# A change to a kernel

A Trainium2 kernel in Tile. Each change is traced through the code before it is run; then its result is given, and at the end why.

## The inputs

From the reference program:

~~~python
D_MODEL = 2048
BATCH = 1
SEQ = 256
DEPTH = 1
N_BRANCH = 4
BRANCH_W = 512
ML_HEADS = 4
ML_DQK = 64
ML_DV = 128
ML_CHUNK = 128
ML_CONV = 3
ATT_WINDOW = (128, 512, 2048)
ATT_DIL = (1, 4, 16)
ATT_NGROUP = 3
ATT_HEADS = 8
ATT_DH = 64
ATT_W = ATT_NGROUP * ATT_HEADS * ATT_DH
SG_CHUNK = 128
SG_GROUPS = 4
SG_DG = BRANCH_W // SG_GROUPS
POOL_WINDOWS = (2, 4, 8, 16)
POOL_DG = BRANCH_W // len(POOL_WINDOWS)
N_EGROUPS = 4
EXP_PER_GROUP = 8
N_EXPERTS = N_EGROUPS * EXP_PER_GROUP
TOP_K = 2
D_EXPERT = 512
MOE_BLOCK = 128
ALPHA = (2.0 * DEPTH) ** 0.25
BETA = (8.0 * DEPTH) ** -0.25
LN_EPS = 1e-5
NEG = -1e30
IN_SIZES = (ML_HEADS * ML_DQK, ML_HEADS * ML_DQK, ML_HEADS * ML_DV, ML_HEADS * ML_DV, 2 * 2 * ML_HEADS,
            ATT_W, ATT_W, ATT_W, BRANCH_W, BRANCH_W, BRANCH_W)
D_IN = sum(IN_SIZES)
IN_SPLITS = tuple(int(c) for c in np.cumsum(IN_SIZES)[:-1])
kernel_name = "hybrid_bidir_mlstm_dilattn_sgmlp_pool_hmoe"
_first_inputs = setup_inputs
~~~

The reference program's inputs, by name, type and shape:

~~~text
x: float32 [1, 256, 2048]
w_in: float32 [1, 2048, 7696]
ml_conv_w: float32 [1, 3, 512]
ml_gate_b: float32 [1, 2, 2, 4]
ml_norm_w: float32 [1, 512]
sg_ln_g: float32 [1, 512]
sg_ln_b: float32 [1, 512]
sg_w: float32 [1, 4, 128, 128]
sg_b: float32 [1, 4, 128]
pool_w: float32 [1, 4, 128, 128]
pool_scale: float32 [1, 512]
w_gate: float32 [1, 2048, 8192]
b_gate: float32 [1, 8192]
w_branch: float32 [1, 4, 512, 2048]
w_out: float32 [1, 2048, 2048]
ln1_g: float32 [1, 2048]
ln1_b: float32 [1, 2048]
w_router_group: float32 [1, 2048, 4]
b_router_group: float32 [1, 4]
w_router_expert: float32 [1, 2048, 32]
b_router_expert: float32 [1, 32]
w_exp_gate: float32 [1, 32, 2048, 512]
w_exp_up: float32 [1, 32, 2048, 512]
w_exp_down: float32 [1, 32, 512, 2048]
ln2_g: float32 [1, 2048]
ln2_b: float32 [1, 2048]
~~~

## The kernel

This version passes the check below. Parts that the changes do not touch are left out, as marked.

~~~python
from contextlib import ExitStack
import concourse.bass as bass
import concourse.tile as tile
from concourse import mybir
from concourse.bass import ds
from concourse.masks import make_identity
from concourse._compat import with_exitstack
F32 = mybir.dt.float32
F32R = mybir.dt.float32r
I32 = mybir.dt.int32
AF = mybir.ActivationFunctionType
OP = mybir.AluOpType
AX = mybir.AxisListType.X
PSUM = bass.MemoryType.PSUM
P = 128
T = 256
D = 2048
KT = D // P
NB = 4
NE = 32
CAP = 64
DE = 512
ALPHA = 2.0 ** 0.25
EPS = 1e-5
NEG = -1e30
# ... lines 26 to 31 stand in the diff
    V, S, G, PE = nc.vector, nc.scalar, nc.gpsimd, nc.tensor
# ... lines 33 to 41 stand in the diff
        return big.tile([P, 4096], dt, tag=tag, name=name)
    def sm(name):
# ... lines 44 to 49 stand in the diff
    G.memset(ones, 1.0)
    upper = glob.tile([P, P], F32, name="upper")
    G.memset(upper, 1.0)
    G.affine_select(upper, upper, pattern=[[1, P]], compare_op=OP.is_gt, fill=0.0, base=0, channel_multiplier=-1)
    rows = glob.tile([84, P], F32, name="rows")
    nc.sync.dma_start(rows[0:64], a["b_gate"].rearrange("(m p) -> m p", p=P))
    nc.sync.dma_start(rows[64:68], a["ml_norm_w"].rearrange("(m p) -> m p", p=P))
    nc.sync.dma_start(rows[68:72], a["pool_scale"].rearrange("(m p) -> m p", p=P))
    nc.sync.dma_start(rows[72:84], a["ml_conv_w"].rearrange("j (m p) -> (j m) p", p=P))
    cols = glob.tile([P, 84], F32, name="cols")
    pt = sm("pt_cols")
    PE.transpose(pt[:, :84], rows, ident[:84, :84])
    V.tensor_copy(cols, pt[:, :84])
    bgate = cols[:, 0:64]
    mlnw = cols[:, 64:68]
    plsc = cols[:, 68:72]
    convw = cols[:, 72:84]
    xh = big_tile("b1", F32R, "xh").rearrange("p (k t) -> p k t", k=KT)
    xl = big_tile("b2", F32R, "xl").rearrange("p (k t) -> p k t", k=KT)
# ... lines 69 to 75 stand in the diff
    def load_split(view, k0, c0, w):
        r = rawp.tile([P, KC, w], F32, tag="raw", name="wraw")
        nc.sync.dma_start(r, view[:, k0:k0 + KC, c0:c0 + w])
        h = splp.tile([P, KC, w], F32R, tag="hi", name="whi")
# ... lines 80 to 90 stand in the diff
                for k in range(KC):
                    kk = k0 + k
                    for i, (wt, x) in enumerate(((h, rh), (h, rl), (l, rh))):
                        PE.matmul(o, wt[:, k, b:b + P], x[:, kk, :],
                                  start=(kk == 0 and i == 0 and (m % 2 == 0)), stop=(kk == nk - 1 and i == 2),
                                  skip_group_check=True)
        return (ps, ps5) if ps5 is not None else ps
    def dense_N(view, nk, c0, rh, rl):
        ps = acc2("ps_n")
        for k0 in range(0, nk, KC):
            h, l = load_split(view, k0, c0, 512)
            for th in range(2):
                o = ps[:, th * 512:(th + 1) * 512]
                for k in range(KC):
                    kk = k0 + k
                    t = slice(th * P, (th + 1) * P)
                    for i, (x, wt) in enumerate(((rh, h), (rh, l), (rl, h))):
                        PE.matmul(o, x[:, kk, t], wt[:, k, :], start=(kk == 0 and i == 0),
                                  stop=(kk == nk - 1 and i == 2))
        return ps
    win = a["w_in"].rearrange("(p k) c -> p k c", p=P)
    wgv = a["w_gate"].rearrange("(p k) c -> p k c", p=P)
# ... lines 113 to 119 stand in the diff
        qk = m5[:, 1032:2056].rearrange("p (m t) -> p m t", m=4)
        vaug = m5[:, 2056:3088].rearrange("p (s h d) -> p s h d", s=2, h=4)
        so = m6[:, 0:1024].rearrange("p (m t) -> p m t", m=4)
# ... lines 123 to 129 stand in the diff
            V.tensor_scalar(qk[:, m], qkp[:, m, 0:256], convw[:, m:m + 1], None, op0=OP.mult)
            for j in (1, 2):
                V.scalar_tensor_tensor(qk[:, m], qkp[:, m, j:j + 256], convw[:, 4 * j + m:4 * j + m + 1], qk[:, m],
                                       op0=OP.mult, op1=OP.add)
        S.activation(m5[:, 1032:2056], m5[:, 1032:2056], AF.Silu)
        V.tensor_scalar(m5[:, 1032:1544], m5[:, 1032:1544], 0.125, None, op0=OP.mult)
        ps = dense_N(win, KT, MV, xh, xl)
        V.memset(vaug[:, :, :, 128:129], 1.0)
        for s in range(2):
            S.activation(vaug[:, s, :, 0:128], ps[:, s * 512:(s + 1) * 512].rearrange("p (h d) -> p h d", h=4), AF.Copy)
        ps, ps5 = dense_T(win, KT, MO, (0, 128, 256, 384, 400), xh, xl, w=528)
        S.activation(m6[:, 0:1024], ps, AF.Sigmoid)
        gs = mix.tile([P, T], F32, name="gs")
        V.tensor_copy(gs[96:128], ps5[96:128, :T])
        NR = 64
        rt = lambda n: mix.tile([NR, T], F32, tag=n, name=n)
        zi, zf = rt("zi"), rt("zf")
        gb = mix.tile([NR, 2], F32, name="gb")
        for t in (zi, zf, gb):
            G.memset(t, 0.0)
        for d in range(2):
            for j, z in enumerate((zi, zf)):
                nc.gpsimd.dma_start(z[32 * d:32 * d + 4], gs[112 + 8 * d + 4 * j:116 + 8 * d + 4 * j])
                nc.gpsimd.dma_start(gb[32 * d:32 * d + 4, j:j + 1], a["ml_gate_b"][d, j].rearrange("(h o) -> h o", o=1))
        V.tensor_scalar(zi, zi, gb[:, 0:1], None, op0=OP.add)
        V.tensor_scalar(zf, zf, gb[:, 1:2], None, op0=OP.add)
        e, w, y, den = rt("e"), rt("w"), rt("y"), rt("den")
        V.scalar_tensor_tensor(e, zf, -1.0, zf, op0=OP.mult, op1=OP.max)
        S.activation(e, e, AF.Exp, scale=-1.0)
        V.tensor_scalar(w, e, 1.0, None, op0=OP.add)
        S.activation(y, w, AF.Ln)
        V.tensor_scalar(w, w, 1.0, None, op0=OP.subtract)
        V.tensor_scalar(den, w, 0.0, None, op0=OP.is_equal)
        V.tensor_tensor(w, w, den, op=OP.add)
        V.tensor_tensor(y, y, den, op=OP.add)
        V.reciprocal(w, w)
        V.tensor_tensor(y, y, w, op=OP.mult)
        V.tensor_tensor(y, y, e, op=OP.mult)
        lf = den
        V.scalar_tensor_tensor(lf, zf, 0.0, y, op0=OP.min, op1=OP.subtract)
        fl2, zi2 = rt("fl2"), rt("zi2")
        for dst, src in ((fl2, lf), (zi2, zi)):
            V.tensor_copy(dst[0:32], src[0:32])
            V.tensor_copy(dst[32:64], src[32:64, ::-1])
        on = rt("on")
        G.memset(on, 1.0)
        bc = rt("w")
        V.tensor_tensor_scan(bc, on, fl2, 0.0, op0=OP.mult, op1=OP.add)
        aa = zi2
        V.tensor_tensor(aa, zi2, bc, op=OP.subtract)
        mm = rt("y")
        V.tensor_tensor_scan(mm, aa, aa, 0.0, op0=OP.max, op1=OP.max)
        flr = rt("e")
        V.tensor_tensor(flr, bc, mm, op=OP.add)
        S.activation(flr, flr, AF.Exp, scale=-1.0)
        arow, nmrow, frow = rt("zi"), rt("zf"), rt("den")
        for dst, src, sc in ((arow, aa, 1.0), (nmrow, mm, -1.0), (frow, flr, 1.0)):
            V.tensor_scalar(dst[0:32], src[0:32], sc, None, op0=OP.mult)
            V.tensor_scalar(dst[32:64], src[32:64, ::-1], sc, None, op0=OP.mult)
        acol = mix.tile([P, 2, NR], F32, name="acol")
        fcol = mix.tile([P, 2, NR], F32, name="fcol")
        for dst, src in ((acol, arow), (fcol, frow)):
            pt = sm("pt_rows")
            for s in range(2):
                PE.transpose(pt[:, s * NR:(s + 1) * NR], src[:, s * P:(s + 1) * P], ident[:NR, :NR])
            V.tensor_copy(dst.rearrange("p s r -> p (s r)"), pt[:, :2 * NR])
        stat = mix.tile([P, 8, 6], F32, name="stat")
        mv = mix.tile([P, 8, 2], F32, name="mv")
        for h in range(4):
            pr = slice(64 * (h % 2), 64 * (h % 2) + 64)
# ... lines 200 to 205 left out
            for d in range(2):
# ... lines 207 to 209 left out
                pT = {}
# ... lines 211 to 222 left out
                for t in range(2):
                    src = [s for s in range(2) if (s <= t if d == 0 else s >= t)]
# ... lines 225 to 242 left out
        epsc = glob.tile([P, 1], F32, name="epsc")
# ... lines 244 to 247 left out
        for h in range(4):
            pt = sm("pt_h")
# ... lines 250 to 255 left out
            V.scalar_tensor_tensor(yt, pt[:, :T], mlnw[:, h:h + 1], so[:, h], op0=OP.mult, op1=OP.mult)
            split(yh[:, 0, h], yl[:, 0, h], yt)
        u = m6[:, 2048:3072].rearrange("p (m t) -> p m t", m=4)
        ps = dense_T(win, KT, SU, (0, 128, 256, 384), xh, xl)
        S.activation(m6[:, 2048:3072], ps, AF.Gelu_apprx_tanh)
        sgw = mix.tile([P, 4, P], F32, name="sgw")
        nc.gpsimd.dma_start(sgw, a["sg_wT"])
        brow = mix.tile([1, 512], F32, name="brow")
        lng = mix.tile([P, 512], F32, name="lng")
        lnb = mix.tile([P, 512], F32, name="lnb")
        bsb = mix.tile([P, 512], F32, name="bsb")
        for dst, nm in ((lng, "sg_ln_g"), (lnb, "sg_ln_b"), (bsb, "sg_b")):
            r = mix.tile([1, 512], F32, tag="brow", name="brow")
            nc.gpsimd.dma_start(r, a[nm].rearrange("(o c) -> o c", o=1))
            G.partition_broadcast(dst, r)
        ps = dense_N(win, KT, SV, xh, xl)
        v = m6[:, 3072:4096].rearrange("p (s c) -> p s c", s=2)
        S.activation(m6[:, 3072:4096], ps, AF.Gelu_apprx_tanh)
        sstat = mix.tile([P, 2, 6], F32, name="sstat")
        smv = mix.tile([P, 2, 2], F32, name="smv")
        srs = mix.tile([P, 2], F32, name="srs")
        for c in range(2):
            V.bn_stats(sstat[:, c], v[:, c])
            V.bn_aggr(smv[:, c], sstat[:, c])
        S.activation(srs, smv[:, :, 1], AF.Sqrt, bias=epsc)
        V.reciprocal(srs, srs)
        for c in range(2):
            V.tensor_scalar(v[:, c], v[:, c], smv[:, c, 0:1], srs[:, c:c + 1], op0=OP.subtract, op1=OP.mult)
            V.tensor_tensor(v[:, c], v[:, c], lng, op=OP.mult)
            V.tensor_tensor(v[:, c], v[:, c], lnb, op=OP.add)
        for g in range(4):
            pm = sm("ps_mix")
            for c in range(2):
                PE.matmul(pm[:, c * P:(c + 1) * P], v[:, c, g * P:(g + 1) * P], sgw[:, g], start=True, stop=True)
            yt = mix.tile([P, T], F32, tag="yt", name="yt", bufs=2)
            for c in range(2):
                V.tensor_tensor(yt[:, c * P:(c + 1) * P], pm[:, c * P:(c + 1) * P], bsb[:, g * P:(g + 1) * P], op=OP.add)
            V.tensor_tensor(yt, yt, u[:, g], op=OP.mult)
            split(yh[:, 2, g], yl[:, 2, g], yt)
        pw = mix.tile([P, 4, P], F32, name="pw")
        nc.gpsimd.dma_start(pw, a["pool_w"].rearrange("g c d -> c g d"))
        ti = mix.tile([P, T], F32, name="ti")
        G.iota(ti, pattern=[[1, T]], base=0, channel_multiplier=0, allow_small_or_imprecise_dtypes=True)
        pp = mix.tile([P, 4, 272], F32, name="pp")
        G.memset(pp, 0.0)
        ps = dense_T(win, KT, PP, (0, 128, 256, 384), xh, xl)
        S.activation(pp[:, :, 8:264], ps.rearrange("p (m t) -> p m t", m=4), AF.Copy)
        for g in range(4):
            h = 1 << g
            cnt = mix.tile([P, T], F32, tag="cnt", name="cnt", bufs=2)
            ct = mix.tile([P, T], F32, tag="ct", name="ct", bufs=2)
            V.tensor_scalar(cnt, ti, float(h), float(T), op0=OP.add, op1=OP.min)
            V.tensor_scalar(ct, ti, float(h), 0.0, op0=OP.subtract, op1=OP.max)
            V.tensor_tensor(cnt, cnt, ct, op=OP.subtract)
            V.reciprocal(cnt, cnt)
            src, n = pp[:, g], 272
            w = 1
            while w < 2 * h:
                n -= w
                nx = mix.tile([P, 272], F32, tag="win", name="win", bufs=2)
                V.tensor_tensor(nx[:, :n], src[:, :n], src[:, w:w + n], op=OP.add)
                src, w = nx, 2 * w
            dd = mix.tile([P, T], F32, tag="dd", name="dd", bufs=2)
            V.tensor_tensor(dd, src[:, 8 - h:8 - h + T], cnt, op=OP.mult)
            V.tensor_tensor(dd, dd, pp[:, g, 8:264], op=OP.subtract)
            po = sm("ps_pool")
            PE.matmul(po[:, :T], pw[:, g], dd, start=True, stop=True)
# ... lines 323 to 329 stand in the diff
        jrow = att.tile([P, T], F32, name="jrow")
        G.iota(jrow.rearrange(perm_o, **pk), pattern=[[1, 4], [4, 4], [16, 16]], base=0, channel_multiplier=0,
               allow_small_or_imprecise_dtypes=True)
        nd = att.tile([P, 2, 512], F32, name="nd")
        pt = sm("pt_j")
        for s in range(2):
            PE.transpose(pt[:, s * P:(s + 1) * P], jrow[:, s * P:(s + 1) * P], ident)
# ... lines 337 to 354 stand in the diff
                                       op0=OP.mult, op1=OP.add)
        qa = big_tile("b5", F32, "qa").rearrange("p (m t) -> p m t", m=16)
        ka = big_tile("b6", F32, "ka").rearrange("p (m t) -> p m t", m=16)
        va = att.tile([P, 3, 2, 512], F32, name="va")
        for g in range(3):
            ps = dense_T(win, KT, AV + 512 * g, (0, 128, 256, 384), xh, xl)
            vT = att.tile([P, 4, T], F32, tag="vT", name="vT")
            for m in range(4):
                S.activation(vT[:, m].rearrange(perm_o, **pk), ps[:, m * T:(m + 1) * T].rearrange(perm_i, **pk), AF.Copy)
            for s in range(2):
                pt = sm("pt_v")
                for m in range(4):
                    PE.transpose(pt[:, m * P:(m + 1) * P], vT[:, m, s * P:(s + 1) * P], ident)
                S.activation(va[:, g, s], pt, AF.Copy)
            ps = dense_T(win, KT, AK + 512 * g, (0, 128, 256, 384), xh, xl)
            for m in range(4):
                V.tensor_copy(ka[:, 4 * g + m].rearrange(perm_o, **pk), ps[:, m * T:(m + 1) * T].rearrange(perm_i, **pk))
            ps = dense_T(win, KT, AQ + 512 * g, (0, 128, 256, 384), xh, xl)
            for m in range(4):
                S.activation(qa[:, 4 * g + m].rearrange(perm_o, **pk), ps[:, m * T:(m + 1) * T].rearrange(perm_i, **pk),
                             AF.Copy, scale=0.125)
        for hp in range(4):
            pso = sm("ps_o")
            for h in (2 * hp, 2 * hp + 1):
                pr = slice(64 * (h % 2), 64 * (h % 2) + 64)
                for s in range(2):
                    own = slice(s * P, (s + 1) * P)
                    pss = sm("ps_att")
                    for g, (o, n) in enumerate(((0, T), (T, P), (T + P, P))):
                        PE.matmul(pss[:, o:o + n], qa[pr, 4 * g + hp, own], ka[pr, 4 * g + hp, slice(0, T) if g == 0 else own],
                                  start=True, stop=True)
                    sc = att.tile([P, 512], F32, tag="sc", name="sc", bufs=2)
                    V.scalar_tensor_tensor(sc, nd[:, s], 2.0 ** (-(h + 1) / 3.0), pss, op0=OP.mult, op1=OP.add)
                    st = att.tile([P, 4], F32, tag="st", name="st", bufs=4)
                    V.tensor_reduce(st[:, 0:1], sc, axis=AX, op=OP.max, negate=True)
                    S.activation(sc, sc, AF.Exp, bias=st[:, 0:1], accum_out=st[:, 1:2])
                    V.reciprocal(st[:, 2:3], st[:, 1:2])
                    V.tensor_scalar(sc, sc, st[:, 2:3], None, op0=OP.mult)
                    ptp = sm("pt_p")
                    for b in range(4):
                        PE.transpose(ptp[:, b * P:(b + 1) * P], sc[:, b * P:(b + 1) * P], ident)
                    pT = att.tile([P, 512], F32, tag="pT", name="pT", bufs=2)
                    S.activation(pT, ptp, AF.Copy)
                    for b, (g, kt) in enumerate(((0, 0), (0, 1), (1, s), (2, s))):
                        PE.matmul(pso[pr, own], va[:, g, kt, 64 * h:64 * h + 64], pT[:, b * P:(b + 1) * P],
                                  start=(b == 0), stop=(b == 3))
            yt = att.tile([P, T], F32, tag="yta", name="yta", bufs=2)
            V.tensor_copy(yt.rearrange(perm_i, **pk), pso[:, :T].rearrange(perm_o, **pk))
            split(yh[:, 1, hp], yl[:, 1, hp], yt)
        mh = big_tile("b5", F32R, "mh").rearrange("p (k t) -> p k t", k=KT)
        ml = big_tile("b6", F32R, "ml").rearrange("p (k t) -> p k t", k=KT)
        for db in range(4):
            mer = att.tile([P, 4 * T], F32, tag="mer", name="mer", bufs=2)
            for i, n in enumerate((0, 2, 3, 1)):
                ps = dense_T(wgv, KT, n * D + 512 * db, (0, 128, 256, 384), xh, xl)
                sig = att.tile([P, 4 * T], F32, tag="sig", name="sig", bufs=2)
                for m in range(4):
                    e = n * 16 + db * 4 + m
                    S.activation(sig[:, m * T:(m + 1) * T], ps[:, m * T:(m + 1) * T], AF.Sigmoid, bias=bgate[:, e:e + 1])
                wb = a["w_branch"][n].rearrange("(k p) c -> p k c", p=P)
                ps = dense_T(wb, 4, 512 * db, (0, 128, 256, 384), yh[:, n], yl[:, n])
                if i == 0:
                    V.tensor_tensor(mer, sig, ps, op=OP.mult)
                else:
# ... lines 419 to 446 stand in the diff
            o = x1[:, s, 512 * c:512 * (c + 1)]
            V.scalar_tensor_tensor(o, xn[:, s, 512 * c:512 * (c + 1)], ALPHA, ps[:, 512 * s:512 * (s + 1)],
# ... lines 449 to 478 stand in the diff
    pt = sm("pt_lg")
    for s in range(2):
        PE.transpose(pt[:, s * 36:(s + 1) * 36], lgT[:, s * P:(s + 1) * P], ident[:36, :36])
    V.tensor_copy(lg.rearrange("p s c -> p (s c)"), pt[:, :72])
    i8 = rt.tile([P, 8], F32, name="i8")
    G.iota(i8, pattern=[[1, 8]], base=0, channel_multiplier=0, allow_small_or_imprecise_dtypes=True)
    r1 = lambda n: rt.tile([P, 2, 1], F32, name=n)
    def bc(t, n):
        return t.to_broadcast([P, 2, n])
    def first_max(src, n, nm):
        mx = r1("mx" + nm)
        V.tensor_reduce(mx, src, axis=AX, op=OP.max)
        eq = rt.tile([P, 2, n], F32, name="eq" + nm)
        V.tensor_tensor(eq, src, bc(mx, n), op=OP.is_equal)
        iv = i8[:, None, :n].to_broadcast([P, 2, n])
        V.scalar_tensor_tensor(eq, eq, -64.0, iv, op0=OP.mult, op1=OP.add)
        ix = r1("ix" + nm)
        V.tensor_reduce(ix, eq, axis=AX, op=OP.min)
        V.tensor_scalar(ix, ix, 64.0, None, op0=OP.add)
        oh = rt.tile([P, 2, n], F32, name="oh" + nm)
        V.tensor_tensor(oh, iv, bc(ix, n), op=OP.is_equal)
        return oh, mx
    goh, gmx = first_max(lg[:, :, 0:4], 4, "g")
    pe4 = rt.tile([P, 2, 4], F32, name="pe4")
    V.tensor_tensor(pe4, lg[:, :, 0:4], bc(gmx, 4), op=OP.subtract)
    S.activation(pe4, pe4, AF.Exp)
    psel = r1("psel")
    V.tensor_reduce(psel, pe4, axis=AX, op=OP.add)
    V.reciprocal(psel, psel)
    le4 = rt.tile([P, 2, 4, 8], F32, name="le4")
    for s in range(2):
        V.tensor_tensor(le4[:, s], lg[:, s, 4:36].rearrange("p (g e) -> p g e", g=4),
                        goh[:, s, :, None].to_broadcast([P, 4, 8]), op=OP.mult)
    le = rt.tile([P, 2, 8], F32, name="le")
    V.tensor_reduce(le, le4.rearrange("p s g e -> p s e g"), axis=AX, op=OP.add)
    oh1, mx1 = first_max(le, 8, "a")
    le2 = rt.tile([P, 2, 8], F32, name="le2")
    V.scalar_tensor_tensor(le2, oh1, NEG, le, op0=OP.mult, op1=OP.add)
    oh2, mx2 = first_max(le2, 8, "b")
    ex, w1s, w2s = r1("ex"), r1("w1s"), r1("w2s")
    V.tensor_tensor(ex, mx2, mx1, op=OP.subtract)
    S.activation(ex, ex, AF.Exp)
    V.tensor_scalar(w1s, ex, 1.0, None, op0=OP.add)
    V.reciprocal(w1s, w1s)
    V.tensor_tensor(w2s, ex, w1s, op=OP.mult)
    V.tensor_tensor(w1s, w1s, psel, op=OP.mult)
    V.tensor_tensor(w2s, w2s, psel, op=OP.mult)
    ohs = rt.tile([P, 2, 8], F32, name="ohs")
    V.tensor_tensor(ohs, oh1, oh2, op=OP.add)
    V.tensor_tensor(oh1, oh1, bc(w1s, 8), op=OP.mult)
    V.tensor_tensor(oh2, oh2, bc(w2s, 8), op=OP.mult)
    V.tensor_tensor(oh1, oh1, oh2, op=OP.add)
    asg = rt.tile([P, 2, NE], F32, name="asg")
    wts = rt.tile([P, 2, NE], F32, name="wts")
    for dst, src in ((asg, ohs), (wts, oh1)):
        for s in range(2):
            V.tensor_tensor(dst[:, s].rearrange("p (g e) -> p g e", g=4), goh[:, s, :, None].to_broadcast([P, 4, 8]),
                            src[:, s, None, :].to_broadcast([P, 4, 8]), op=OP.mult)
    pp_ = sm("ps_pos")
    PE.matmul(pp_[:, 0:32], upper, asg[:, 0], start=True, stop=True)
    PE.matmul(pp_[:, 32:64], ones, asg[:, 0], start=True, stop=False)
    PE.matmul(pp_[:, 32:64], upper, asg[:, 1], start=False, stop=True)
    PE.matmul(pp_[:, 64:96], ones, asg[:, 0], start=True, stop=False)
    PE.matmul(pp_[:, 64:96], ones, asg[:, 1], start=False, stop=True)
    pos = rt.tile([P, 2, NE], F32, name="pos")
    V.scalar_tensor_tensor(pos.rearrange("p s e -> p (s e)"), pp_[:, 0:64], 1.0, asg.rearrange("p s e -> p (s e)"),
                           op0=OP.add, op1=OP.mult)
    V.tensor_scalar(pos, pos, 1.0, None, op0=OP.subtract)
    cnt = rt.tile([1, NE + 1], I32, name="cnt")
    V.tensor_copy(cnt[:, 0:NE], pp_[0:1, 64:96])
# ... lines 549 to 628 stand in the diff
        V.tensor_copy(pcol[:, 1, :, None], wts[:, :, ds(e, 1)])
        oh = ex_p.tile([P, 2, CAP], F32, tag="oh", name="oh_l", bufs=2)
        ow = ex_p.tile([P, 2, CAP], F32, tag="ow", name="ow_l", bufs=2)
# ... lines 632 to 638 stand in the diff
                for s in range(2):
                    PE.matmul(pd[:, j * CAP:(j + 1) * CAP], x1k[:, s, k + j], oh[:, s], start=(s == 0), stop=(s == 1))
            V.tensor_copy(xe[:, k:k + 8].rearrange("p k c -> p (k c)"), pd)
        gu = acc2("gu_l")
        for wv, o0 in ((w1v, 0), (w3v, 512)):
            for k0 in range(0, KT, 2):
                wt = ring.tile([P, 1024], F32, tag="er", name="er_l")
                nc.sync.dma_start(wt, wv[ds(e, 1), :, k0 * DE:(k0 + 2) * DE].rearrange("e p f -> (e p) f"))
# ... lines 647 to 660 stand in the diff
            PE.transpose(pt[:CAP, s * P:(s + 1) * P], ow[:, s], ident)
        cb = ex_p.tile([P, 2 * P], F32, tag="cb", name="cb_l", bufs=2)
        V.tensor_copy(cb[:CAP], pt[:CAP, :2 * P])
        for hf in range(2):
            py = acc2("py_l")
            for k in range(4):
                wt = ring.tile([P, 1024], F32, tag="er", name="er_l")
                nc.sync.dma_start(wt, w2v[ds(e, 1), :, k, hf * 1024:(hf + 1) * 1024].rearrange("e p c -> (e p) c"))
# ... lines 669 to 675 stand in the diff
                    pc = sm("ps_cl")
# ... lines 677 to 694 stand in the diff
def _layout(inputs):
    import numpy as _np
    arr = {n: _np.asarray(inputs[n])[0] for n in _SAME}
    arr["sg_b"] = arr["sg_b"].reshape(-1)
    x = _np.asarray(inputs["x"])[0]
    arr["x"] = x
    arr["xT"] = x.T
    arr["sg_wT"] = _np.asarray(inputs["sg_w"])[0].transpose(2, 0, 1)
    return {n: _np.ascontiguousarray(v) for n, v in arr.items()}
def kernel(**inputs):
    import numpy as _np
    import concourse.bacc as _bacc
    import concourse.tile as _tile
    from concourse import mybir as _mybir
    from concourse.bass_utils import run_bass_kernel_spmd as _run
    nc = _bacc.Bacc("TRN2", target_bir_lowering=False, num_devices=1)
    arrays, args = {}, {}
    for name, v in _layout(inputs).items():
        arrays[f"in_{name}_dram"] = v
        args[name] = nc.dram_tensor(f"in_{name}_dram", v.shape, _mybir.dt.from_np(v.dtype), kind="ExternalInput").ap()
    out = nc.dram_tensor("out_0_dram", (T, D), F32, kind="ExternalOutput").ap()
# ... lines 716 to 718 left out
    return r.results[0]["out_0_dram"].reshape(1, T, D)
~~~

## The check

Each version is built for the chip and then run in the instruction-level simulator with its race detector on. The run must end, and the outputs must be finite and agree with the reference within bounds. A version can fail by a data race, a semaphore race, a deadlock, NaN or inf, wrong values, a read of memory that it has not written, or a refusal by the build. The simulator fills memory that was never written with NaN and refuses most reads of bytes that still belong to an earlier tile. Tile gives a tile its slot at its first write; tiles of one tag take their slots in the order in which the code first writes them, while other ready work may be reordered; a deadlock over slots is found when the kernel is built. The race detector takes semaphore waits and drains, with what follows from them, as order. Queue order serves between TensorE's matmuls and transposes, except in the row-tile case below; on another engine it does not order a compute instruction's write after an earlier compute instruction's read, whatever the distance. It also counts as data races, when nothing orders them, two engines on one PSUM bank and 32-partition quadrant, reads included; two matmuls from different row tiles of one tiling mode into one bank and quadrant; and two Pool instructions in which different Q7 cores both read or both write the same 16 partitions, the cores being counted from each operand's start partition. A wait on an engine's compute instruction covers its earlier compute instructions. Most reads of SBUF or PSUM bytes last written under another tensor's name are refused, padding included.

## Change 1, to the kernel above

~~~diff
--- before.py
+++ after.py
@@ -26,6 +26,7 @@
 MQ, MV, MO, AQ, AK, AV, SU, SV, PP = 0, 512, 1024, 1552, 3088, 4624, 6160, 6672, 7184
 KC = 2
 RAWN, SPLN = 8, 3
+RING, LATE = 30, 8
 @with_exitstack
 def kernel_body(ctx: ExitStack, tc: tile.TileContext, a, out):
     nc = tc.nc
@@ -33,9 +34,10 @@
     def pool(name, bufs=1, **kw):
         return ctx.enter_context(tc.tile_pool(name=name, bufs=bufs, **kw))
     glob = pool("glob")
-    rawp = pool("rawp", RAWN)
-    splp = pool("splp", SPLN)
-    big = pool("big")
+    dense = ctx.enter_context(ExitStack())
+    big = dense.enter_context(tc.tile_pool(name="big", bufs=1))
+    rawp = dense.enter_context(tc.tile_pool(name="rawp", bufs=RAWN))
+    splp = dense.enter_context(tc.tile_pool(name="splp", bufs=SPLN))
     pacc = pool("pacc", 2, space=PSUM)
     psm = pool("psm", 4, space=PSUM)
     def big_tile(tag, dt, name):
@@ -44,6 +46,9 @@
         return psm.tile([P, 512], F32, tag="sm", name=name)
     def acc2(name):
         return pacc.tile([P, 1024], F32, tag="acc", name=name)
+    wr = glob.tile([P, KT, 36], F32, name="wr")
+    nc.gpsimd.dma_start(wr[:, :, 0:4], a["w_router_group"].rearrange("(k p) c -> p k c", p=P))
+    nc.gpsimd.dma_start(wr[:, :, 4:36], a["w_router_expert"].rearrange("(k p) c -> p k c", p=P))
     ident = glob.tile([P, P], F32, name="ident")
     make_identity(nc, ident)
     ones = glob.tile([P, P], F32, name="ones")
@@ -69,7 +74,7 @@
     def split(hi, lo, src):
         S.activation(hi, src, AF.Copy)
         V.tensor_tensor(lo, src, hi.bitcast(F32), op=OP.subtract)
-    for c in range(4):
+    def load_x(c):
         r = rawp.tile([P, 4, T], F32, tag="raw", name="xraw")
         nc.sync.dma_start(r, a["xT"].rearrange("(p k) t -> p k t", p=P)[:, 4 * c:4 * c + 4])
         split(xh[:, 4 * c:4 * c + 4], xl[:, 4 * c:4 * c + 4], r)
@@ -80,11 +85,13 @@
         l = splp.tile([P, KC, w], F32R, tag="lo", name="wlo")
         split(h, l, r)
         return h, l
-    def dense_T(view, nk, c0, blocks, rh, rl, w=512):
+    def dense_T(view, nk, c0, blocks, rh, rl, w=512, first=False):
         tiles = []
         ps = acc2("ps_t")
         ps5 = sm("ps_t5") if len(blocks) > 4 else None
         for k0 in range(0, nk, KC):
+            if first and k0 % 4 == 0:
+                load_x(k0 // 4)
             h, l = load_split(view, k0, c0, w)
             for m, b in enumerate(blocks):
                 o = ps[:, m * T:(m + 1) * T] if m < 4 else ps5[:, :T]
@@ -113,7 +120,7 @@
     wov = a["w_out"].rearrange("(k p) c -> p k c", p=P)
     yh = big_tile("b3", F32R, "yh").rearrange("p (n k t) -> p n k t", n=NB, k=4)
     yl = big_tile("b4", F32R, "yl").rearrange("p (n k t) -> p n k t", n=NB, k=4)
-    with tc.tile_pool(name="mix", bufs=1) as mix:
+    with tc.tile_pool(name="mix", bufs=1, side="right") as mix:
         m5 = big_tile("b5", F32, "m5")
         m6 = big_tile("b6", F32, "m6")
         qkp = m5[:, 0:1032].rearrange("p (m t) -> p m t", m=4)
@@ -123,7 +130,7 @@
         hh = m6[:, 1024:2048].rearrange("p (s c) -> p s c", s=2)
         V.memset(qkp[:, :, 0:1], 0.0)
         V.memset(qkp[:, :, 257:258], 0.0)
-        ps = dense_T(win, KT, MQ, (0, 128, 256, 384), xh, xl)
+        ps = dense_T(win, KT, MQ, (0, 128, 256, 384), xh, xl, first=True)
         for m in range(4):
             S.activation(qkp[:, m, 1:257], ps[:, m * T:(m + 1) * T], AF.Copy)
         for m in range(4):
@@ -323,7 +330,7 @@
             yt = mix.tile([P, T], F32, tag="yt", name="yt", bufs=2)
             V.tensor_scalar(yt, po[:, :T], plsc[:, g:g + 1], None, op0=OP.mult)
             split(yh[:, 3, g], yl[:, 3, g], yt)
-    with tc.tile_pool(name="att", bufs=1, reuse_waits="tile") as att:
+    with tc.tile_pool(name="att", bufs=1, side="right", reuse_waits="tile") as att:
         perm_o = "p (c b a) -> p c b a"
         perm_i = "p (a b c) -> p c b a"
         pk = dict(c=4, b=4)
@@ -337,18 +344,18 @@
         icol = att.tile([P, 2], F32, name="icol")
         for s in range(2):
             V.tensor_copy(icol[:, s:s + 1], pt[:, s * P:s * P + 1])
-            dist = att.tile([P, T], F32, tag="dist", name="dist")
+            dist = att.tile([P, T], F32, tag="yta", name="dist", bufs=2)
             V.tensor_scalar(dist, jrow, icol[:, s:s + 1], None, op0=OP.subtract)
             V.scalar_tensor_tensor(dist, dist, -1.0, dist, op0=OP.mult, op1=OP.max)
             V.tensor_scalar(nd[:, s, 0:T], dist, 64.0, NEG, op0=OP.is_gt, op1=OP.mult)
             V.scalar_tensor_tensor(nd[:, s, 0:T], dist, -1.0, nd[:, s, 0:T], op0=OP.mult, op1=OP.add)
-            dint = att.tile([P, P], I32, tag="dint", name="dint")
+            dint = att.tile([P, P], I32, tag="pT", name="dint", bufs=2)
             V.tensor_copy(dint, dist[:, s * P:(s + 1) * P])
             for g, msk in ((1, 3), (2, 15)):
                 o = nd[:, s, T + P * (g - 1):T + P * g]
-                dm = att.tile([P, P], I32, tag="dm", name="dm")
+                dm = att.tile([P, P], I32, tag="pT", name="dm", bufs=2)
                 V.tensor_scalar(dm, dint, msk, None, op0=OP.bitwise_and)
-                dmf = att.tile([P, P], F32, tag="dmf", name="dmf")
+                dmf = att.tile([P, P], F32, tag="sc", name="dmf", bufs=2)
                 V.tensor_copy(dmf, dm)
                 V.tensor_scalar(o, dmf, 0.0, NEG, op0=OP.is_gt, op1=OP.mult)
                 V.scalar_tensor_tensor(o, dist[:, s * P:(s + 1) * P], -(2.0 ** (-8.0 * g / 3.0)), o,
@@ -419,28 +426,25 @@
                     V.tensor_tensor(sig, sig, ps, op=OP.mult)
                     V.tensor_tensor(mer, mer, sig, op=OP.add)
             split(mh[:, 4 * db:4 * db + 4], ml[:, 4 * db:4 * db + 4], mer.rearrange("p (k t) -> p k t", k=4))
+    x1p = pool("x1p", side="right", reuse_waits="tile")
+    x1 = x1p.tile([P, 2, D], F32, name="x1")
     xn = big_tile("b1", F32, "xn").rearrange("p (s c) -> p s c", s=2)
-    x1 = big_tile("b2", F32, "x1").rearrange("p (s c) -> p s c", s=2)
-    def ln_rows(nm, tag, stage):
-        dst = big_tile(tag, F32, nm)
-        r = big_tile(stage, F32, nm + "row")
-        for j, k in enumerate("gb"):
-            nc.gpsimd.dma_start(r[0:1, j * D:(j + 1) * D], a[nm + "_" + k].rearrange("(o c) -> o c", o=1))
-        G.partition_broadcast(dst, r[0:1])
-        return dst[:, 0:D], dst[:, D:2 * D]
-    g1, b1 = ln_rows("ln1", "b3", "b4")
+    gb = big_tile("b3", F32, "ln1gb")
+    gbr = big_tile("b4", F32, "ln1row")
+    for j, k in enumerate("gb"):
+        nc.gpsimd.dma_start(gbr[0:1, j * D:(j + 1) * D], a["ln1_" + k].rearrange("(o c) -> o c", o=1))
+    G.partition_broadcast(gb, gbr[0:1])
     for s in range(2):
         nc.gpsimd.dma_start(xn[:, s], a["x"][s * P:(s + 1) * P])
     stat = glob.tile([P, 2, 4, 6], F32, name="lstat")
-    def ln_apply(s, src, dst, g, b, nm):
+    def ln_stats(s):
         mv = glob.tile([P, 2], F32, tag="lmv", name="lmv", bufs=2)
-        rs = glob.tile([P, 1], F32, tag="lrs", name="lrs", bufs=2)
+        rs = glob.tile([P, 2], F32, tag="lrs", name="lrs", bufs=2)
         V.bn_aggr(mv, stat[:, s])
-        S.activation(rs, mv[:, 1:2], AF.Sqrt, bias=epsc)
-        V.reciprocal(rs, rs)
-        V.tensor_scalar(src, src, mv[:, 0:1], rs, op0=OP.subtract, op1=OP.mult)
-        V.tensor_tensor(src, src, g, op=OP.mult)
-        V.tensor_tensor(dst, src, b, op=OP.add)
+        S.activation(rs[:, 0:1], mv[:, 1:2], AF.Sqrt, bias=epsc)
+        V.reciprocal(rs[:, 0:1], rs[:, 0:1])
+        V.scalar_tensor_tensor(rs[:, 1:2], mv[:, 0:1], -1.0, rs[:, 0:1], op0=OP.mult, op1=OP.mult)
+        return mv, rs
     for c in range(4):
         ps = dense_N(wov, KT, 512 * c, mh, ml)
         for s in range(2):
@@ -449,30 +453,33 @@
                                    op0=OP.mult, op1=OP.add)
             V.bn_stats(stat[:, s, c], o)
     for s in range(2):
-        ln_apply(s, x1[:, s], x1[:, s], g1, b1, "1")
-    x1T = big_tile("b3", F32, "x1T").rearrange("p (k t) -> p k t", k=KT)
-    acc = big_tile("b4", F32, "acc").rearrange("p (s c) -> p s c", s=2)
-    G.tensor_scalar(acc.rearrange("p s c -> p (s c)"), x1.rearrange("p s c -> p (s c)"), ALPHA, None, op0=OP.mult)
+        mv, rs = ln_stats(s)
+        for c in range(4):
+            cc = slice(512 * c, 512 * (c + 1))
+            o = x1[:, s, cc]
+            S.activation(o, o, AF.Identity, bias=rs[:, 1:2], scale=rs[:, 0:1])
+            V.tensor_tensor(o, o, gb[:, cc], op=OP.mult)
+            (G if c % 2 else V).tensor_tensor(o, o, gb[:, D + 512 * c:D + 512 * (c + 1)], op=OP.add)
+    dense.close()
+    ring = pool("ring", RING, reuse_waits="tile")
+    ex_p = pool("ex", 1, reuse_waits="tile")
+    rt = pool("rt", 1, reuse_waits="tile")
+    acc = ex_p.tile([P, 2, D], F32, name="acc")
     x1k = x1.rearrange("p s (q k) -> p s k q", k=KT)
-    for k in range(0, KT, 2):
-        pt = sm("pt_x1")
-        for j in range(2):
-            for s in range(2):
-                PE.transpose(pt[:, (2 * j + s) * P:(2 * j + s + 1) * P], x1k[:, s, k + j], ident)
-        S.activation(x1T[:, k:k + 2].rearrange("p k t -> p (k t)"), pt, AF.Copy)
-    rt = pool("rt", 1)
-    wrs = rt.tile([P, KT * 36], F32, name="wrs")
-    nc.gpsimd.dma_start(wrs[:, 0:64], a["w_router_group"].rearrange("(p k) c -> p (k c)", p=P))
-    nc.gpsimd.dma_start(wrs[:, 64:576], a["w_router_expert"].rearrange("(p k) c -> p (k c)", p=P))
-    wr = rt.tile([P, KT, 36], F32, name="wr")
-    G.tensor_copy(wr[:, :, 0:4], wrs[:, 0:64].rearrange("p (k c) -> p k c", k=KT))
-    G.tensor_copy(wr[:, :, 4:36], wrs[:, 64:576].rearrange("p (k c) -> p k c", k=KT))
     rb = rt.tile([36, 1], F32, name="rb")
     nc.gpsimd.dma_start(rb[0:4], a["b_router_group"].rearrange("(c o) -> c o", o=1))
     nc.gpsimd.dma_start(rb[4:36], a["b_router_expert"].rearrange("(c o) -> c o", o=1))
     pl = sm("ps_lg")
-    for k in range(KT):
-        PE.matmul(pl[:36, :T], wr[:, k], x1T[:, k], start=(k == 0), stop=(k == KT - 1))
+    for s in range(2):
+        for k0 in range(0, KT, 4):
+            pt = sm("pt_x1")
+            for j in range(4):
+                PE.transpose(pt[:, j * P:(j + 1) * P], x1[:, s, (k0 + j) * P:(k0 + j + 1) * P], ident)
+            xt = rt.tile([P, 512], F32, tag="x1T", name="x1T", bufs=2)
+            S.activation(xt, pt, AF.Copy)
+            for j in range(4):
+                PE.matmul(pl[:36, s * P:(s + 1) * P], wr[:, k0 + j], xt[:, j * P:(j + 1) * P],
+                          start=(k0 + j == 0), stop=(k0 + j == KT - 1))
     lgT = rt.tile([36, T], F32, name="lgT")
     V.tensor_scalar(lgT, pl[:36, :T], rb, None, op0=OP.add)
     lg = rt.tile([P, 2, 36], F32, name="lg")
@@ -549,80 +556,13 @@
     V.tensor_reduce(cnt[:, NE:NE + 1], pp_[0:1, 64:96], axis=AX, op=OP.max)
     i64 = rt.tile([P, CAP], F32, name="i64")
     G.iota(i64, pattern=[[1, CAP]], base=0, channel_multiplier=0, allow_small_or_imprecise_dtypes=True)
-    g2, b2 = ln_rows("ln2", "b3", "b1")
-    ring = pool("ring", 5)
-    ex_p = pool("ex", 1)
-    nload = [0]
     def eload(src):
-        i = nload[0]
-        nload[0] += 1
-        if i % 2:
-            t = rawp.tile([P, 1024], F32, tag="raw", name="eraw")
-        else:
-            t = ring.tile([P, 1024], F32, tag="er", name="er")
+        t = ring.tile([P, 1024], F32, tag="er", name="er")
         nc.sync.dma_start(t, src)
         return t
     w1v = a["w_exp_gate"].rearrange("e (p k) f -> e p (k f)", p=P)
     w3v = a["w_exp_up"].rearrange("e (p k) f -> e p (k f)", p=P)
     w2v = a["w_exp_down"].rearrange("e (p k) c -> e p k c", p=P)
-    GE = 4
-    for g in range(NE // GE):
-        oh = ex_p.tile([P, 2, GE, CAP], F32, tag="oh", name="oh", bufs=2)
-        ow = ex_p.tile([P, 2, GE, CAP], F32, tag="ow", name="ow", bufs=2)
-        eg = slice(GE * g, GE * g + GE)
-        for s in range(2):
-            V.tensor_tensor(oh[:, s], i64[:, None, :].to_broadcast([P, GE, CAP]),
-                            pos[:, s, eg, None].to_broadcast([P, GE, CAP]), op=OP.is_equal)
-            V.tensor_tensor(ow[:, s], oh[:, s], wts[:, s, eg, None].to_broadcast([P, GE, CAP]), op=OP.mult)
-        xe = big_tile("b5" if g % 2 == 0 else "b6", F32, "xe").rearrange("p (k e c) -> p k e c", k=KT, e=GE)
-        for k in range(0, KT, 2):
-            pd = sm("ps_d")
-            for j in range(2):
-                for s in range(2):
-                    PE.matmul(pd[:, j * 256:(j + 1) * 256], x1k[:, s, k + j], oh[:, s].rearrange("p e c -> p (e c)"),
-                              start=(s == 0), stop=(s == 1))
-            (S.activation if k % 4 else lambda o, i, f: V.tensor_copy(o, i))(
-                xe[:, k:k + 2].rearrange("p k e c -> p (k e c)"), pd, AF.Copy)
-        for pr in range(GE // 2):
-            e0 = GE * g + 2 * pr
-            gu = acc2("gu")
-            for wv, o0 in ((w1v, 0), (w3v, 512)):
-                for k0 in range(0, KT, 2):
-                    wt = [eload(wv[e0 + j][:, k0 * DE:(k0 + 2) * DE]) for j in range(2)]
-                    for k in range(2):
-                        for j in range(2):
-                            PE.matmul(gu[64 * j:64 * j + 64, o0:o0 + 512], xe[:, k0 + k, 2 * pr + j],
-                                      wt[j][:, k * DE:(k + 1) * DE], start=(k0 + k == 0), stop=(k0 + k == KT - 1))
-            hs = ex_p.tile([P, DE], F32, tag="hs", name="hs", bufs=2)
-            S.activation(hs, gu[:, 0:512], AF.Silu)
-            V.tensor_tensor(hs, hs, gu[:, 512:1024], op=OP.mult)
-            hsk = hs.rearrange("p (f k) -> p k f", k=4)
-            pt = sm("pt_hs")
-            for k in range(4):
-                PE.transpose(pt[:, k * P:(k + 1) * P], hsk[:, k], ident)
-            hT = ex_p.tile([P, 4, P], F32, tag="hT", name="hT", bufs=2)
-            S.activation(hT.rearrange("p k c -> p (k c)"), pt, AF.Copy)
-            pt = sm("pt_ow")
-            for s in range(2):
-                PE.transpose(pt[:, s * P:(s + 1) * P], ow[:, s, 2 * pr:2 * pr + 2].rearrange("p e c -> p (e c)"), ident)
-            cb = ex_p.tile([P, 2 * P], F32, tag="cb", name="cb", bufs=2)
-            V.tensor_copy(cb, pt[:, :2 * P])
-            for hf in range(2):
-                py = acc2("py")
-                for k in range(4):
-                    wt = [eload(w2v[e0 + j][:, k, hf * 1024:(hf + 1) * 1024]) for j in range(2)]
-                    for c in range(2):
-                        for j in range(2):
-                            PE.matmul(py[64 * j:64 * j + 64, c * 512:(c + 1) * 512], hT[:, k, 64 * j:64 * j + 64],
-                                      wt[j][:, c * 512:(c + 1) * 512], start=(k == 0), stop=(k == 3))
-                ys = ex_p.tile([P, 1024], F32, tag="ys", name="ys", bufs=1)
-                S.activation(ys, py, AF.Copy)
-                for s in range(2):
-                    for c in range(2):
-                        pc = sm("ps_c")
-                        PE.matmul(pc, cb[:, s * P:(s + 1) * P], ys[:, c * 512:(c + 1) * 512], start=True, stop=True)
-                        o = acc[:, s, hf * 1024 + c * 512:hf * 1024 + (c + 1) * 512]
-                        V.tensor_tensor(o, o, pc, op=OP.add)
     def late_block(e, b):
         pcol = ex_p.tile([P, 2, 2], F32, tag="pcol", name="pcol")
         V.tensor_scalar(pcol[:, 0, :, None], pos[:, :, ds(e, 1)], float(b * CAP), None, op0=OP.subtract)
@@ -632,7 +572,7 @@
         for s in range(2):
             V.tensor_scalar(oh[:, s], i64, pcol[:, 0, s:s + 1], None, op0=OP.is_equal)
             V.tensor_scalar(ow[:, s], oh[:, s], pcol[:, 1, s:s + 1], None, op0=OP.mult)
-        xe = big_tile("b5", F32, "xe_l")[:, 0:KT * CAP].rearrange("p (k c) -> p k c", k=KT)
+        xe = ex_p.tile([P, KT, CAP], F32, tag="xe", name="xe_l", bufs=2)
         for k in range(0, KT, 8):
             pd = sm("ps_dl")
             for j in range(8):
@@ -647,14 +587,14 @@
                 for k in range(2):
                     PE.matmul(gu[:CAP, o0:o0 + 512], xe[:, k0 + k], wt[:, k * DE:(k + 1) * DE],
                               start=(k0 + k == 0), stop=(k0 + k == KT - 1))
-        hs = ex_p.tile([P, DE], F32, tag="hs", name="hs_l", bufs=2)
+        hs = ex_p.tile([P, DE], F32, tag="hs", name="hs_l")
         S.activation(hs[:CAP], gu[:CAP, 0:512], AF.Silu)
         V.tensor_tensor(hs[:CAP], hs[:CAP], gu[:CAP, 512:1024], op=OP.mult)
         hsk = hs[:CAP].rearrange("p (f k) -> p k f", k=4)
         pt = sm("pt_l")
         for k in range(4):
             PE.transpose(pt[:, k * CAP:(k + 1) * CAP], hsk[:, k], ident[:CAP, :CAP])
-        hT = ex_p.tile([P, 4, CAP], F32, tag="hT", name="hT_l", bufs=2)
+        hT = ex_p.tile([P, 4, CAP], F32, tag="hT", name="hT_l")
         V.tensor_copy(hT.rearrange("p k c -> p (k c)"), pt[:, :4 * CAP])
         pt = sm("pt_l2")
         for s in range(2):
@@ -669,7 +609,7 @@
                 for c in range(2):
                     PE.matmul(py[:CAP, c * 512:(c + 1) * 512], hT[:, k], wt[:, c * 512:(c + 1) * 512],
                               start=(k == 0), stop=(k == 3))
-            ys = ex_p.tile([P, 1024], F32, tag="ys", name="ys_l")
+            ys = ex_p.tile([P, 1024], F32, tag="ys", name="ys_l", bufs=2)
             V.tensor_copy(ys[:CAP], py[:CAP])
             for s in range(2):
                 for c in range(2):
@@ -677,18 +617,106 @@
                     PE.matmul(pc, cb[:CAP, s * P:(s + 1) * P], ys[:CAP, c * 512:(c + 1) * 512], start=True, stop=True)
                     o = acc[:, s, hf * 1024 + c * 512:hf * 1024 + (c + 1) * 512]
                     V.tensor_tensor(o, o, pc, op=OP.add)
-    most = nc.values_load(cnt[0:1, NE:NE + 1], min_val=0, max_val=T)
+    def dispatch(p):
+        oh = ex_p.tile([P, 2, 2, CAP], F32, tag="oh", name="oh", bufs=2)
+        ow = ex_p.tile([P, 2, 2, CAP], F32, tag="ow", name="ow", bufs=2)
+        eg = slice(2 * p, 2 * p + 2)
+        for s in range(2):
+            V.tensor_tensor(oh[:, s], i64[:, None, :].to_broadcast([P, 2, CAP]),
+                            pos[:, s, eg, None].to_broadcast([P, 2, CAP]), op=OP.is_equal)
+        xe = ex_p.tile([P, KT, 2, CAP], F32, tag="xe", name="xe", bufs=2)
+        for k in range(0, KT, 4):
+            pd = sm("ps_d")
+            for j in range(4):
+                for s in range(2):
+                    PE.matmul(pd[:, j * P:(j + 1) * P], x1k[:, s, k + j], oh[:, s].rearrange("p e c -> p (e c)"),
+                              start=(s == 0), stop=(s == 1))
+            (S.activation if k % 8 else lambda o, i, f: V.tensor_copy(o, i))(
+                xe[:, k:k + 4].rearrange("p k e c -> p (k e c)"), pd, AF.Copy)
+        for s in range(2):
+            V.tensor_tensor(ow[:, s], oh[:, s], wts[:, s, eg, None].to_broadcast([P, 2, CAP]), op=OP.mult)
+        return xe, ow
+    def gate_up(p, xe):
+        gu = acc2("gu")
+        for wv, o0 in ((w1v, 0), (w3v, 512)):
+            for k0 in range(0, KT, 2):
+                wt = [eload(wv[2 * p + j][:, k0 * DE:(k0 + 2) * DE]) for j in range(2)]
+                for k in range(2):
+                    for j in range(2):
+                        PE.matmul(gu[64 * j:64 * j + 64, o0:o0 + 512], xe[:, k0 + k, j],
+                                  wt[j][:, k * DE:(k + 1) * DE], start=(k0 + k == 0), stop=(k0 + k == KT - 1))
+        hs = ex_p.tile([P, DE], F32, tag="hs", name="hs")
+        S.activation(hs, gu[:, 0:512], AF.Silu)
+        V.tensor_tensor(hs, hs, gu[:, 512:1024], op=OP.mult)
+        return hs
+    def down(p, hs, ow, last):
+        hsk = hs.rearrange("p (f k) -> p k f", k=4)
+        pt = sm("pt_hs")
+        for k in range(4):
+            PE.transpose(pt[:, k * P:(k + 1) * P], hsk[:, k], ident)
+        hT = ex_p.tile([P, 4, P], F32, tag="hT", name="hT")
+        S.activation(hT.rearrange("p k c -> p (k c)"), pt, AF.Copy)
+        pt = sm("pt_ow")
+        for s in range(2):
+            PE.transpose(pt[:, s * P:(s + 1) * P], ow[:, s].rearrange("p e c -> p (e c)"), ident)
+        cb = ex_p.tile([P, 2 * P], F32, tag="cb", name="cb", bufs=2)
+        V.tensor_copy(cb, pt[:, :2 * P])
+        for hf in range(2):
+            py = acc2("py")
+            for k in range(4):
+                wt = [eload(w2v[2 * p + j][:, k, hf * 1024:(hf + 1) * 1024]) for j in range(2)]
+                for c in range(2):
+                    for j in range(2):
+                        PE.matmul(py[64 * j:64 * j + 64, c * 512:(c + 1) * 512], hT[:, k, 64 * j:64 * j + 64],
+                                  wt[j][:, c * 512:(c + 1) * 512], start=(k == 0), stop=(k == 3))
+            ys = ex_p.tile([P, 1024], F32, tag="ys", name="ys", bufs=2)
+            S.activation(ys[:, 0:512], py[:, 0:512], AF.Copy)
+            V.tensor_copy(ys[:, 512:1024], py[:, 512:1024])
+            for s in range(2):
+                for c in range(2):
+                    pc = sm("ps_c")
+                    PE.matmul(pc, cb[:, s * P:(s + 1) * P], ys[:, c * 512:(c + 1) * 512], start=True, stop=True)
+                    o = acc[:, s, hf * 1024 + c * 512:hf * 1024 + (c + 1) * 512]
+                    V.tensor_tensor(o, o, pc, op=OP.add)
+                    if last:
+                        V.bn_stats(stat[:, s, 2 * hf + c], o)
+    NP = NE // 2
+    nxt = dispatch(0)
+    G.tensor_scalar(acc.rearrange("p s c -> p (s c)"), x1.rearrange("p s c -> p (s c)"), ALPHA, None, op0=OP.mult)
+    for p in range(NP):
+        xe, ow = nxt
+        if p == LATE:
+            most = nc.values_load(cnt[0:1, NE:NE + 1], min_val=0, max_val=T)
+        hs = gate_up(p, xe)
+        if p + 1 < NP:
+            nxt = dispatch(p + 1)
+        down(p, hs, ow, p == NP - 1)
     with tc.If(most > CAP):
         with tc.For_i(0, NE) as e:
             n = nc.values_load(cnt[0:1, ds(e, 1)], min_val=0, max_val=T)
             for b in range(1, T // CAP):
                 with tc.If(n > b * CAP):
                     late_block(e, b)
+        for s in range(2):
+            for c in range(4):
+                V.bn_stats(stat[:, s, c], acc[:, s, 512 * c:512 * (c + 1)])
+    gb2 = []
+    for nm in ("ln2_g", "ln2_b"):
+        t = ex_p.tile([P, D], F32, tag="xe", name=nm, bufs=2)
+        for c in range(2):
+            r = ring.tile([P, 1024], F32, tag="er", name="lnrow")
+            nc.gpsimd.dma_start(r[0:1], a[nm][c * 1024:(c + 1) * 1024].rearrange("(o c) -> o c", o=1))
+            G.partition_broadcast(t[:, c * 1024:(c + 1) * 1024], r[0:1])
+        gb2.append(t)
     for s in range(2):
+        mv, rs = ln_stats(s)
         for c in range(4):
-            V.bn_stats(stat[:, s, c], acc[:, s, 512 * c:512 * (c + 1)])
-        ln_apply(s, acc[:, s], acc[:, s], g2, b2, "2")
-        nc.sync.dma_start(out[s * P:(s + 1) * P], acc[:, s])
+            cc = slice(512 * c, 512 * (c + 1))
+            o = acc[:, s, cc]
+            V.scalar_tensor_tensor(o, o, mv[:, 0:1], gb2[0][:, cc], op0=OP.subtract, op1=OP.mult)
+            V.scalar_tensor_tensor(o, o, rs[:, 0:1], gb2[1][:, cc], op0=OP.mult, op1=OP.add)
+            if c % 2:
+                nc.sync.dma_start(out[s * P:(s + 1) * P, 512 * (c - 1):512 * (c + 1)], acc[:, s, 512 * (c - 1):512 * (c + 1)])
 _SAME = ["w_in", "ml_conv_w", "ml_gate_b", "ml_norm_w", "sg_ln_g", "sg_ln_b", "sg_b", "pool_w", "pool_scale", "w_gate",
          "b_gate", "w_branch", "w_out", "ln1_g", "ln1_b", "w_router_group", "b_router_group", "w_router_expert",
          "b_router_expert", "w_exp_gate", "w_exp_up", "w_exp_down", "ln2_g", "ln2_b"]
~~~

### Trace

1. The hunks, in order.
- `RING, LATE = 30, 8`: new constants.
- `big`, `rawp`, `splp` move into the `dense` stack; `pacc` (2×2 banks) and `psm` (4 banks) stay.
- `wr` [128,16,36] moves to `glob`, loaded with `(k p) c -> p k c`.
- The x loop becomes `load_x(c)`, called in `dense_T` when `first`.
- `mix` and `att` get `side="right"`.
- `dist` joins tag `yta`; `dint` and `dm` join `pT`; `dmf` joins `sc`; all `bufs=2`.
- `x1` gets pool `x1p`; `gb` takes `b3`, `gbr` takes `b4`; `ln_stats` returns `rs` [128,2].
- LN1 runs per 512 columns on S, V, G; `dense.close()`; `ring`, `ex_p`, `rt` open; the router is rewritten.
- The old expert loop goes; `late_block` changes `xe`, `hs`, `hT`, `ys`.
- `dispatch`, `gate_up`, `down` run per expert pair; `most` is loaded at p=8; LN2 and the stores are rewritten.

2. `load_x`. With `KC = 2`, k0 runs 0,2,…,14 and `load_x` fires at k0=0,4,8,12 with c=0..3. It writes `xh[:, 4c:4c+4]`. Trip k0=2 reads kk=2,3, from c=0; trip k0=14 reads 14,15, from c=3. Each slice is written ahead of its read. The lines between the allocation of `xh` and the MQ call show no earlier reader of x.

3. Tag `pT` in the `s` loop, two slots A and B, one tag shared by two names. The code order for s=0:
- `V.tensor_copy(dint, ...)` writes `dint`, slot A.
- g=1: `V.tensor_scalar(dm, dint, 3, ...)` writes `dm`#1, slot B; `V.tensor_copy(dmf, dm)` is its last read, so B is released.
- g=2: `V.tensor_scalar(dm, dint, 15, ...)` needs a slot while it reads `dint`. Does it wait on itself? It needs only B, which `dm`#1 released after its copy. `dint` is released after this read.
- s=1: `dint` takes A, then `dm` takes B twice in the same way.

At most two `pT` tiles are live. A fixed rotation A,B,A would put `dm`#2 on `dint`'s slot and deadlock. Tile takes slots from the tag's free ones at first write, so B is available. `dint` at 512 B fits the 2048 B slot. Tag `yta`: `dist` is live one per s. Tag `sc`: `dmf` is dead after `V.tensor_scalar(o, dmf, ...)`. All three are finished before attention uses these tags.

4. LN1. `rs[:, 1:2] = mv0 * -1 * rs0`, so `Identity(o*rs0 + rs1)` equals (o−mean)·rstd. Gamma is `gb[:, cc]`; beta is `gb[:, D+512c:...]`, matching `gbr` filled g then b. The GpSimd add has only SBUF operands, all starting at partition 0. The order from V to G to the PE transposes is a tracked dependency on `x1`. `b3` and `b4` held `yh` and `yl`, last read in the merge loop.

5. Pool lifetimes. `dense.close()` frees `big`, `rawp`, `splp`. After it, `late_block` takes `xe` from `ex_p`, `eload` uses `ring` only, and `ln_rows` is gone, so no printed line touches a closed pool. `stat`, `wr`, `epsc`, `ident` are in `glob`; `x1` is on the right side. The pools opened after `dense` and still open are the PSUM pools and right-side `x1p`. `ring`, `ex_p`, `rt` reuse the freed bytes with `reuse_waits="tile"`, the option that `att` carried over `mix`'s bytes. The Trainium skill does not say how the builder treats `side` or this closing order.

6. SBUF in the expert phase, bytes per partition.
- `ring` 30×4096 = 122880; `x1` 16384.
- `ex_p`: `acc` 16384, `oh` 2048, `ow` 2048, `xe` 2×8192, `hs` 2048, `hT` 2048, `cb` 2048, `ys` 8192, `pcol` about 32: 51232.
- `rt`: `x1T` 4096, `lgT` 1024, `lg` 288, `asg`/`wts`/`pos`/`le4`/`i64` 1280, small tiles about 1200: about 7900.
- `glob`: `wr` 2304, three 512 B matrices, `rows` 512, `cols` 336, `stat` 192, small: about 5100.

The sum is about 203500. The Trainium skill (SBUF — State Buffer) gives about 208 KiB usable, 212992 B, which leaves some 9 KiB.

Dense phase: `glob` grows by 2304, while `att` loses `dist` 1024 and three 512 B tags, 2560 in all. `mix` gains the 2304 without relief, and part of its tiles is left out, so that total cannot be formed. `x1p` opens after `att` closes.

7. Router. The transpose of `x1[:, s, (k0+j)*128:...]` puts feature k·128+p on partition p, and `wr[p, k]` holds row k·128+p; they agree. Both DMAs cover columns 0:4 and 4:36. In `pl`, group s=0 runs k=0..15 into columns 0:128 and ends before s=1 starts at 128:256. The Trainium skill (PSUM — Partial Sum Buffer) says a first matmul clears bits, not data, so s=0's sums survive. `pl` holds one `sm` slot and `pt` rotates in the other three. The PE input `xt` is in SBUF.

8. `dispatch(p)`. `oh[:, s]` flattens to 2×64 = 128 columns; `pd` holds four groups j, each closed (s=0,1) before the next opens. k=0,8 copy on V and k=4,12 on S, each on its own `pd` tile. `x1k` is feature q·16+k, which matches `w1v`'s `(p k)`. `xe[:, k0+k, j]` is [128,64] and goes with expert 2p+j.

9. Slots across the pipeline. p=0: `xe`0, `ow`0 live; `gate_up(0)` reads `xe`0; `dispatch(1)` takes the second `xe`, `oh`, `ow`; `down(0)` frees `ow`0. At p=7, `dispatch(8)` needs `ow`6's slot, freed in `down(6)`. At p=15 no dispatch follows. `hs` with one slot: `hs`(p+1) follows the transposes of `down(p)`, which depend on nothing later. `hT` is the same. In `acc2`, `gu` is released after the `hs` product, and the two `py` alternate. `ring` needs two tiles live of 30.

10. Two engines on `py`. S reads columns 0:512 and V reads 512:1024. The tile is 4096 B, banks 0 and 1 of its slot, so the readers sit on different banks. The `gu` and `py` halves j=0,1 write partitions 0:64 and 64:128, different quadrants with K=128, so column tiles and no row tiles.

11. `acc`. `G.tensor_scalar(acc, x1, ALPHA)` writes all 4096 elements and precedes the first add in `down(0)`. With `last`, `bn_stats(stat[:, s, 2*hf+c], o)` covers columns hf·1024+c·512 = 512·(2hf+c), for all eight (s, index) pairs. If the overflow branch runs, it recomputes all eight after `late_block`; otherwise the p=15 values stand. `cnt` is written before p=8. `most` stays in registers until the `If`; whether the builder accepts that span is not shown.

12. LN2. `ln2_g` and `ln2_b` take both `xe` slots at 8192 B each, after the `If`, when `xe`14, `xe`15 and `xe_l` are released. They are first written in code order, so they cannot take a slot ahead of `xe_l`. `r[0:1]` is written and only `r[0:1]` is read. Both halves of `t` are written. ((o−mean)·g)·rstd + b is the right formula. Stores at c=1,3 cover 0:1024 and 1024:2048.

13. Weighing. No printed line leads to a certain fault. The riskiest new access is `dm`#2 sharing `pT` with live `dint`; `V.tensor_copy(dmf, dm)` frees the other slot and closes it. A refusal over space in the `mix` phase or over pool closing order remains possible but rests on unseen parts. The forecast is a pass.

Verdict before the run: it passes the check (chance of passing: 66 in 100).

### Result

The version passed the check.

## Why change 1 passed

A near version deadlocked:

~~~text
DeadlockException: Deadlock detected!
Tile ow_l_12810 (needed by I-12778, BassTileConditionalBlock from kernel.py::690) is waiting for a slot of tag 'ow' of pool 'ex' (bufs=2); only 1 of that tag's slots is held (by ow_12610), but this control-flow block can't start until as many are free as its body uses.
If the tiles on a line above must be live at the same time, raise bufs= for their tag or give some of them another tag.
  line 741, in kernel: with _tile.TileContext(nc) as tc:
~~~

From that version to this one:

~~~diff
--- before.py
+++ after.py
@@ -688,14 +688,17 @@
         if p == LATE:
             most = nc.values_load(cnt[0:1, NE:NE + 1], min_val=0, max_val=T)
-            with tc.If(most > CAP):
-                with tc.For_i(0, NE) as e:
-                    n = nc.values_load(cnt[0:1, ds(e, 1)], min_val=0, max_val=T)
-                    for b in range(1, T // CAP):
-                        with tc.If(n > b * CAP):
-                            late_block(e, b)
         hs = gate_up(p, xe)
         if p + 1 < NP:
             nxt = dispatch(p + 1)
         down(p, hs, ow, p == NP - 1)
+    with tc.If(most > CAP):
+        with tc.For_i(0, NE) as e:
+            n = nc.values_load(cnt[0:1, ds(e, 1)], min_val=0, max_val=T)
+            for b in range(1, T // CAP):
+                with tc.If(n > b * CAP):
+                    late_block(e, b)
+        for s in range(2):
+            for c in range(4):
+                V.bn_stats(stat[:, s, c], acc[:, s, 512 * c:512 * (c + 1)])
     gb2 = []
     for nm in ("ln2_g", "ln2_b"):
~~~

The version holds because the overflow block `with tc.If(most > CAP):` stands after the pair loop; only the `values_load` stays at `p == LATE`. The deciding rule comes from the message: a control-flow block "can't start until as many are free as its body uses". The body traces `late_block` for b = 1, 2, 3, each with an `ow_l` tile of tag `ow`, `bufs=2`. One held slot was enough to stop the block, so it needs both.

In the near version the block stood at p = 8, ahead of `gate_up(8)`. `nxt = dispatch(p + 1)` at p = 7 had already written the `ow` of pair 8, likely `ow_12610`. Its last read is the transpose in `down(8)`, which follows the block. `ow_l_12810` waited for that slot, and the slot's release waited for the block. The build found the deadlock, so no program existed.

After the loop, `if p + 1 < NP` issues no dispatch at p = 15, and `down(15)` makes the last reads of `ow`, `cb` and `ys`, so their slots come free. Since `late_block` now adds to `acc` after the `last` statistics, the `V.bn_stats` loop inside the `If` recomputes all 8 entries. No message shows that this branch executed; its values count as not run. The simulator pass settles nothing about the chip.

The trace in hindsight. Steps 9 and 12 came nearest to deciding it: "At p=15 no dispatch follows", and `xe` is released around the `If`. No step tested the block's demand for free `ow` slots at entry, the risk the near version exposed; step 13 ranked `dm` on tag `pT` first instead.

The sums of step 6 recount: `ex_p` 51232 B, about 203500 B against about 208 KiB.

Step 6 (space in `mix`) rested on left-out lines; step 5 (`side`, closing order) and step 11 (span of `most`) rested on unshown builder behaviour. The result settles all three: the build accepted them. It also confirms step 3's free-slot reading for `dint` and `dm`.

To carry over. When a `tc.If` block is placed in or after a software-pipelined loop and shares pool tags with it, list for each shared tag the tiles that are live across the block's entry and compare the free slots with what the body uses. A prefetched tile whose last read follows the block and cannot be reordered ahead of it holds its slot against the block.
